# A change to a kernel

A Trainium2 kernel in Tile for eight cores. Each change is traced through the code before it is run; then its result is given, and at the end why.

## The inputs

From the reference program:

~~~python
D_MODEL = 1024
BATCH = 1
SEQ = 512
DEPTH = 2
GRID_W = 64
CTX_LEN = 256
N_MIXERS = 2
EXPAND = 2
E_WIDTH = EXPAND * D_MODEL
HEAD_K = 128
N_HEADS = E_WIDTH // HEAD_K
HEAD_V = E_WIDTH // N_HEADS
CHUNK = 16
CONV_W = 31
EPS = 1e-6
kernel_name = "hgrn2_conformer_hybrid_dit"
_first_inputs = setup_float32
_narrow_inputs = setup_float32
~~~

The reference program's inputs, by name, type and shape, before any split over the cores:

~~~text
x: bfloat16 [1, 512, 1024]
c: bfloat16 [1, 1024]
ctx: bfloat16 [1, 256, 1024]
c_ctx: bfloat16 [1024]
norm_g: bfloat16 [2, 1024]
ada_w: bfloat16 [2, 1024, 3072]
ada_b: bfloat16 [2, 3072]
hgrn_w_in: bfloat16 [1, 1024, 10240]
hgrn_lb_logits: bfloat16 [2, 1, 2048]
hgrn_norm_g: bfloat16 [1, 128]
hgrn_w_out: bfloat16 [1, 2048, 1024]
conv_w_in: bfloat16 [1, 1024, 6144]
conv_b_in: bfloat16 [1, 6144]
conv_dw: bfloat16 [1, 31, 2048]
conv_dw_b: bfloat16 [1, 2048]
conv_ln_g: bfloat16 [1, 2048]
conv_ln_b: bfloat16 [1, 2048]
conv_w_out: bfloat16 [1, 2048, 1024]
conv_b_out: bfloat16 [1, 1024]
final_norm_g: bfloat16 [1024]
~~~

## The kernel

This version passes the check below. Parts that the changes do not touch are left out, as marked.

~~~python
import concourse.bass as bass
import concourse.tile as tile
from concourse import mybir
from concourse.masks import make_identity
BF = mybir.dt.bfloat16
F32 = mybir.dt.float32
U16 = mybir.dt.uint16
AF = mybir.ActivationFunctionType
ALU = mybir.AluOpType
G8 = [list(range(8))]
EPS = 1e-6
T = 512
C = 256
TT = T + C
# ... lines 15 to 25 left out
def kernel(tc, ins, outs):
    nc = tc.nc
    def after(inst, *pre):
        for p in pre:
            tc.add_manual_dep(
                inst.ins, p.ins.name,
                mybir.DependencyInfo(mybir.DependencyClass.Sync, mybir.DependencyReason.DATA),
                reason="order",
            )
        return inst
    def bcast(dst, src, sem_n, pattern, kind="repeat"):
        with tc.collective(replica_groups=G8, shared_outs=[dst], sems=1) as cc:
            (recv,) = cc.sems
            inc = cc.remote_dma_broadcast_einops(dst, src, remote_sem=recv, **{kind: pattern})
            cc.wait_inc(recv, inc, acquire=[dst])
    pools = []
    def sb(name):
        p = tc.sbuf_pool(name=name, bufs=1)
        return p
# ... lines 45 to 74 stand in the diff
                return [nc.sync.dma_start(out=adaw[i][:, :, 256:384], in_=src[:, bass.ds(pid * 128 + 2048, 128)].rearrange(
                            "(k p) n -> p k n", p=128)),
                        nc.sync.dma_start(out=adab[i][:, 256:384],
                                          in_=ins["ada_b"][i:i + 1, bass.ds(pid * 128 + 2048, 128)])]
            return [nc.sync.dma_start(out=adaw[i][:, :, 0:256], in_=src[:, bass.ds(pid * 256, 256)].rearrange(
# ... lines 80 to 97 stand in the diff
                nc.tensor.transpose(out_ap, in_ap, idn)
            ppar = PA.tile([128, 32], BF, name="ppar")
            nc.tensor.transpose(ppar[:], par0[:, :], ident[0:32, 0:32])
            parT = W.tile([128, 32], F32, name="parT")
            nc.vector.tensor_copy(parT[:], ppar[:])
            ce = W.tile([128, 16], F32, name="ce")
            nc.scalar.activation(ce[:], parT[:, 0:16], AF.Exp, scale=-1.0)
            nc.vector.tensor_scalar(ce[:], ce[:], EMAX, 1.0, op0=ALU.min, op1=ALU.add)
# ... lines 106 to 109 left out
            def ada_mm(pa, i, js):
                for j in js:
                    for k in range(8):
                        nc.tensor.matmul(pa[:, j, :], lhsT=adaw[i][:, k, j * 128:(j + 1) * 128], rhs=cs[:, k, :],
                                         start=(k == 0), stop=False)
                    nc.tensor.matmul(pa[:, j, :], lhsT=adab[i][:, j * 128:(j + 1) * 128], rhs=ones[0:1, 0:2],
                                     start=False, stop=True)
            pa0 = PA.tile([128, 2, 2], F32, name="pa0")
            ada_mm(pa0, 0, (0, 1))
            m0 = W.tile([128, 2, 2], F32, name="ada_m0")
            cp0 = nc.vector.tensor_copy(m0[:], pa0[:])
# ... lines 121 to 180 stand in the diff
                pt = PA.tile([128, 8, 128], BF, name="pt", bufs=3)
                for k in range(8):
                    nc.tensor.transpose(pt[:, k, :], xt[n][:, k * 128:(k + 1) * 128], ident[:])
                if n % 2 == 0:
# ... lines 185 to 194 stand in the diff
                return PB.tile([128, w], dt, name="mm", bufs=3)
            def sigmoid_from(name, src_ps, w, srcs):
                e = S.tile([128, w], F32, name=f"e_{w}", bufs=2)
                lo = 0
                for ps, n in srcs:
                    nc.scalar.activation(e[:, lo:lo + n], ps, AF.Exp, scale=-1.0)
                    lo += n
                nc.vector.tensor_scalar(e[:], e[:], EMAX, None, op0=ALU.min)
                L = e
                nc.scalar.activation(L[:], e[:], AF.Ln, bias=1.0)
                f = S.tile([128, w], F32 if w == TT else BF, name=f"f_{w}", bufs=2)
                nc.scalar.activation(f[:], L[:], AF.Exp, scale=-1.0)
                return L, f
            def gemm_cm(j, h, lo, n):
                ps = mm_tile()
                for k in range(8):
                    nc.tensor.matmul(ps[:, 0:n], lhsT=win[:, k, j, h * 128:(h + 1) * 128], rhs=hT[:, k, lo:lo + n],
                                     start=(k == 0), stop=(k == 7))
                return ps
            vt = S.tile([128, 6, 256], BF, name="vt")
            def gemm_v():
                for n in range(6):
                    ps = mm_tile()
                    for k in range(8):
# ... lines 219 to 229 stand in the diff
                nc.gpsimd.memset(cb[:, 0:1], 0.0)
                nc.vector.tensor_tensor_scan(cb[:, 1:T + 1], onesf[:], L[:, 0:T], 0.0, op0=ALU.mult, op1=ALU.add)
                cc = S.tile([128, C + 1], F32, name="zcc", bufs=2)
                nc.gpsimd.memset(cc[:, 0:1], 0.0)
                nc.vector.tensor_tensor_scan(cc[:, 1:C + 1], onesf[:, 0:C], L[:, T:TT], 0.0, op0=ALU.mult, op1=ALU.add)
                kt = S.tile([128, C], BF, name="zkt", bufs=2)
                ex = S.tile([128, C], BF, name="zex", bufs=2)
                if d == 0:
                    ng = S.tile([128, 1], F32, name=f"ng{nm}")
# ... lines 239 to 243 left out
                ktp = PB.tile([128, 2, 128], BF, name="tp")
# ... lines 245 to 249 left out
                R = cb[:, o + 8:o + 8 + 31 * 16 + 1:16]
# ... lines 251 to 264 left out
                sl = {}
# ... lines 266 to 280 left out
                FA = S.tile([128, 176], F32, name="zFA", bufs=3)
# ... lines 282 to 287 left out
            def sig_mul(name, ps, scalar=None):
                L, sg = sigmoid_from(name, None, T, [(ps[:], T)])
                out = S.tile([128, T], BF, name=f"o_{name}")
                if scalar is None:
                    nc.vector.tensor_tensor(out[:], ps[:], sg[:], op=ALU.mult)
                else:
                    nc.vector.scalar_tensor_tensor(out[:], ps[:], scalar, sg[:], op0=ALU.mult, op1=ALU.mult)
                return out
            par1T = W.tile([128, 13], F32, name="par1T")
            def attend(h, d, fg, qs):
                nm = f"{h}{d}"
                kh, FA, sl = fg["kh"], fg["FA"], fg["sl"]
# ... lines 300 to 311 left out
                for lv in range(1, 5):
# ... lines 313 to 315 left out
                    for who, src, side in (("k", kh, 0 if d == 0 else 1), ("q", qh, 1 if d == 0 else 0)):
# ... lines 317 to 320 left out
                        ov = t[:].rearrange("p (a b c) -> p a b c", b=nb, c=16)
                        eng = nc.vector if lv < 3 else nc.gpsimd
# ... lines 323 to 326 left out
                nc.tensor.matmul(sc[:].rearrange("p a b -> p (a b)"), lhsT=zrow[:, 0:128], rhs=zrow[:], start=True, stop=False,
                                 skip_group_check=True)
# ... lines 329 to 344 left out
                for p in range(8):
                    n, base = p // 2, 64 * (p % 2)
                    so, to = (base, base + 32) if d == 0 else (base + 32, base)
                    nc.tensor.matmul(sc[so:so + 32, n, to:to + 32], lhsT=lev[1]["k"][:, 32 * p:32 * p + 32],
                                     rhs=lev[1]["q"][:, 32 * p:32 * p + 32], start=False, stop=False, skip_group_check=True,
                                     tile_position=(0, so))
# ... lines 351 to 354 left out
                hi = PB.tile([128, 2, 512], F32, name="hi")
# ... lines 356 to 367 left out
            def state(h, d, fg):
                ps = PB.tile([128, 128], F32, name="tp")
                for i in range(2):
                    nc.tensor.matmul(ps[:], lhsT=fg["ktT"][:, i, :], rhs=vt[:, 4 + i, h * 128:(h + 1) * 128],
                                     start=(i == 0), stop=(i == 1))
                s0 = S.tile([128, 128], BF, name=f"s0{h}{d}")
                nc.scalar.copy(s0[:], ps[:])
                return s0
            def readout(h, at, s0, gsil):
# ... lines 377 to 381 left out
                for d in range(2):
                    A, H = at[d]["A"], at[d]["H"]
                    for n in range(4):
                        seq.append((128 * n, 128, vs(n), A[:, n, :]))
                    for p in range(2):
                        s, t = (2 * p, 2 * p + 1) if d == 0 else (2 * p + 1, 2 * p)
                        seq.append((128 * t, 128, vs(s), H[:, 512 + 128 * p:640 + 128 * p]))
                    for i in range(2):
                        s, t = (i, 2) if d == 0 else (2 + i, 0)
                        seq.append((128 * t, 256, vs(s), H[:, 256 * i:256 * i + 256]))
# ... lines 392 to 423 stand in the diff
                nc.tensor.matmul(pa1[:, 3, :], lhsT=adaw[0][:, k, 256:384], rhs=cs[:, k, :], start=(k == 0), stop=False)
            nc.tensor.matmul(pa1[:, 3, :], lhsT=adab[0][:, 256:384], rhs=ones[0:1, 0:2], start=False, stop=True)
            m1 = W.tile([128, 4], F32, name="ada_m1")
# ... lines 427 to 489 stand in the diff
                    nc.tensor.matmul(po[:], lhsT=wo[:, 2 * r + h, :], rhs=yall[h][:, r, :],
                                     start=(h == 0 and r == 0), stop=(h == 1 and r == 7))
            nc.vector.scalar_tensor_tensor(x1b[:], po[:], m1[:, 3:4], xTm[:], op0=ALU.mult, op1=ALU.add)
            bcast(x1all[:], x1b[:], 1, "R p f -> S p R f")
            x1s = X.tile([128, T], BF, name="x1s")
            nc.scalar.activation(x1s[:], x1b[:], AF.Square)
            sp = PC.tile([128, 4], F32, name="c5")
            for n in range(4):
                nc.tensor.matmul(sp[:, n:n + 1], lhsT=x1s[:, n * 128:(n + 1) * 128], rhs=ones[:, 0:1], start=True, stop=True)
            ssp = X.tile([128, 4], F32, name="ssp")
            nc.vector.tensor_copy(ssp[:], sp[:])
            ssa = X.tile([128, 8, 4], F32, name="ssa")
            bcast(ssa[:], ssp[:], 1, "R p f -> S p R f")
            bcast(xr[:], x1b[:].rearrange("p (s c) -> p s c", c=64), 1, "R p S c -> S p R c", kind="rearrange")
            sst = X.tile([128, 4], F32, name="sst")
            nc.vector.tensor_reduce(sst[:], ssa[:].rearrange("p r n -> p n r"), axis=mybir.AxisListType.X, op=ALU.add)
# ... lines 506 to 562 stand in the diff
                c2 = X.tile([128, T], BF, name=f"c2{t}")
                nc.vector.tensor_tensor(c2[:], c[:], c[:], op=ALU.mult)
                for n in range(4):
                    for b, src in enumerate((c, c2)):
                        nc.tensor.matmul(st[:, n, b, t:t + 1], lhsT=src[:, n * 128:(n + 1) * 128], rhs=ones[:, 0:1],
                                         start=True, stop=True)
                cv.append(c)
            sts = X.tile([128, 4, 2], F32, name="sts")
            nc.vector.tensor_reduce(sts[:], st[:], axis=mybir.AxisListType.X, op=ALU.add)
# ... lines 572 to 574 left out
            nc.vector.tensor_reduce(stt[:].rearrange("p n b -> p (n b)"), sta[:].rearrange("p r f -> p f r"),
                                    axis=mybir.AxisListType.X, op=ALU.add)
# ... lines 577 to 582 left out
            nc.vector.tensor_scalar(var[:], var[:], 0.0, EPS, op0=ALU.max, op1=ALU.add)
            nhalf = X.tile([128, 4], F32, name="nhalf")
            nc.vector.memset(nhalf[:], -0.5)
            rsd = X.tile([128, 4], F32, name="rsd")
            nc.gpsimd.tensor_tensor(rsd[:], var[:], nhalf[:], op=ALU.pow)
# ... lines 588 to 599 stand in the diff
                lb.append(l)
            y2 = X.tile([128, 2, T], BF, name="y2")
            for t in range(2):
# ... lines 603 to 613 stand in the diff
            for s in range(8):
                pp = PE_.tile([128, 512], F32, name="pp", bufs=4)
                for t in range(2):
                    for c in range(2):
                        nc.tensor.matmul(pp[64 * c:64 * c + 64, :], lhsT=y2[:, t, 64 * s:64 * s + 64],
                                         rhs=cwg[:, t, 512 * c:512 * c + 512], start=(t == 0), stop=(t == 1),
                                         tile_position=(0, 64 * c), skip_group_check=True)
# ... lines 621 to 624 left out
            bcast(prt[:], part[:], 1, "R p S f -> S p R f", kind="rearrange")
            pf = PE_.tile([128, 512], F32, name="pf")
            for k in range(8):
                c, o = k // 4, (k % 4) * 128
                nc.tensor.matmul(pf[64 * c:64 * c + 64, o:o + 128], lhsT=xr[:, k, :], rhs=ident[:], start=(k % 4 == 0),
                                 stop=False, tile_position=(0, 64 * c), skip_group_check=True)
            for c in range(2):
                nc.tensor.matmul(pf[64 * c:64 * c + 64, :], lhsT=ones[0:1, 0:64], rhs=cbg[0:1, 512 * c:512 * c + 512],
# ... lines 633 to 658 stand in the diff
~~~

## The check

Each version is built for the chip and then run in the instruction-level simulator with its race detector on. The run must end, and the outputs must be finite and agree with the reference within bounds. A version can fail by a data race, a semaphore race, a deadlock, NaN or inf, wrong values, a read of memory that it has not written, or a refusal by the build. The simulator fills memory that was never written with NaN and refuses most reads of bytes that still belong to an earlier tile. Tile gives a tile its slot at its first write; tiles of one tag take their slots in the order in which the code first writes them, while other ready work may be reordered; a deadlock over slots is found when the kernel is built. The race detector takes semaphore waits and drains, with what follows from them, as order. Queue order serves between TensorE's matmuls and transposes, except in the row-tile case below; on another engine it does not order a compute instruction's write after an earlier compute instruction's read, whatever the distance. It also counts as data races, when nothing orders them, two engines on one PSUM bank and 32-partition quadrant, reads included; two matmuls from different row tiles of one tiling mode into one bank and quadrant; and two Pool instructions in which different Q7 cores both read or both write the same 16 partitions, the cores being counted from each operand's start partition. A wait on an engine's compute instruction covers its earlier compute instructions. Most reads of SBUF or PSUM bytes last written under another tensor's name are refused, padding included.

## Change 1, to the kernel above

~~~diff
--- before.py
+++ after.py
@@ -45,30 +45,19 @@
     with tc.sbuf_pool(name="w", bufs=1) as W:
         S_cm = tc.sbuf_pool(name="s", bufs=1)
         S = S_cm.__enter__()
+        xt = [S.tile([128, 1024], BF, name=f"xt{n}") for n in range(6)]
+        def load_x(n, eng):
+            src = ins["x"][0, n * 128:(n + 1) * 128, :] if n < 4 else ins["ctx"][0, (n - 4) * 128:(n - 3) * 128, :]
+            return eng.dma_start(out=xt[n][:], in_=src)
+        par0 = W.tile([32, 128], BF, name="par0")
+        adaw = [W.tile([128, 8, 384], BF, name=f"adaw{i}") for i in range(2)]
+        adab = [W.tile([1, 384], BF, name=f"adab{i}") for i in range(2)]
         pid = nc.sync.partition_id()
-        nc.scalar.preload_act_table_set("natural_log_exp_and_others")
-        ident = W.tile([128, 128], BF, name="ident")
-        make_identity(nc, ident[:])
-        ones = W.tile([128, 128], BF, name="ones")
-        nc.vector.memset(ones[:], 1.0)
-        onesf = W.tile([128, T], F32, name="onesf")
-        nc.gpsimd.memset(onesf[:], 1.0)
-        zrow = W.tile([1, 512], BF, name="zrow")
-        nc.vector.memset(zrow[:], 0.0)
-        epsc = W.tile([128, 1], F32, name="epsc")
-        nc.vector.memset(epsc[:], EPS)
-        mask = W.tile([128, 2, 128], BF, name="mask")
-        nc.gpsimd.memset(mask[:], 1.0)
-        nc.gpsimd.affine_select(out=mask[:, 0, :], in_=mask[:, 0, :], compare_op=ALU.is_ge, fill=0.0,
-                                base=0, pattern=[[1, 128]], channel_multiplier=-1)
-        nc.gpsimd.affine_select(out=mask[:, 1, :], in_=mask[:, 1, :], compare_op=ALU.is_ge, fill=0.0,
-                                base=0, pattern=[[-1, 128]], channel_multiplier=1)
-        par0 = W.tile([32, 128], BF, name="par0")
+        load_x(0, nc.scalar)
+        load_x(1, nc.scalar)
         nc.scalar.dma_start(out=par0[0:8, :], in_=ins["c"][0, :].rearrange("(k p) -> k p", p=128))
         nc.scalar.dma_start(out=par0[8:16, :], in_=ins["c_ctx"][:].rearrange("(k p) -> k p", p=128))
         nc.scalar.dma_start(out=par0[16:32, :], in_=ins["norm_g"][:, :].rearrange("l (k p) -> (l k) p", p=128))
-        adaw = [W.tile([128, 8, 384], BF, name=f"adaw{i}") for i in range(2)]
-        adab = [W.tile([1, 384], BF, name=f"adab{i}") for i in range(2)]
         def load_ada(i, gate):
             src = ins["ada_w"][i]
             if gate:
@@ -80,18 +69,31 @@
                         "(k p) n -> p k n", p=128)),
                     nc.sync.dma_start(out=adab[i][:, 0:256], in_=ins["ada_b"][i:i + 1, bass.ds(pid * 256, 256)])]
         load_ada(0, False)
-        xt = []
-        for n in range(6):
-            t = S.tile([128, 1024], BF, name=f"xt{n}")
-            if n < 4:
-                nc.scalar.dma_start(out=t[:], in_=ins["x"][0, n * 128:(n + 1) * 128, :])
-            xt.append(t)
+        load_x(2, nc.sync)
+        load_x(3, nc.sync)
         win = S.tile([128, 8, 5, 256], BF, name="win")
         def load_win(j):
             return nc.sync.dma_start(
                 out=win[:, :, j, :],
                 in_=ins["hgrn_w_in"][0, :, bass.ds(pid * 256 + j * 2048, 256)].rearrange("(k p) n -> p k n", p=128))
         load_win(2)
+        nc.scalar.preload_act_table_set("natural_log_exp_and_others")
+        ident = W.tile([128, 128], BF, name="ident")
+        make_identity(nc, ident[:])
+        ones = W.tile([128, 128], BF, name="ones")
+        nc.vector.memset(ones[:], 1.0)
+        epsc = W.tile([128, 1], F32, name="epsc")
+        nc.vector.memset(epsc[:], EPS)
+        zrow = W.tile([1, 512], BF, name="zrow")
+        nc.vector.memset(zrow[:], 0.0)
+        onesf = W.tile([128, T], F32, name="onesf")
+        nc.gpsimd.memset(onesf[:], 1.0)
+        mask = W.tile([128, 2, 128], BF, name="mask")
+        nc.gpsimd.memset(mask[:], 1.0)
+        nc.gpsimd.affine_select(out=mask[:, 0, :], in_=mask[:, 0, :], compare_op=ALU.is_ge, fill=0.0,
+                                base=0, pattern=[[1, 128]], channel_multiplier=-1)
+        nc.gpsimd.affine_select(out=mask[:, 1, :], in_=mask[:, 1, :], compare_op=ALU.is_ge, fill=0.0,
+                                base=0, pattern=[[-1, 128]], channel_multiplier=1)
         pm = [None, None]
         with tc.psum_pool(name="psA", bufs=1) as PA:
             def transpose_to(out_ap, in_ap, idn):
@@ -121,60 +123,54 @@
             al0 = W.tile([128, 8, 2, 2], F32, name="ada_all0")
             bcast(al0[:], m0[:], 1, "R p a b -> S p R a b")
             for n in range(4, 6):
-                after(nc.scalar.dma_start(out=xt[n][:], in_=ins["ctx"][0, (n - 4) * 128:(n - 3) * 128, :]), cp0)
-            gs0 = W.tile([128, 2, 8], F32, name="gs0")
-            sh0 = W.tile([128, 2, 8], F32, name="sh0")
-            for a in range(2):
-                rd = nc.vector.tensor_copy(sh0[:, a, :].rearrange("p (r j) -> p r j", j=2), al0[:, 0:4, 0:2, a])
-                nc.vector.scalar_tensor_tensor(
-                    gs0[:, a, :].rearrange("p (r j) -> p r j", j=2), al0[:, 4:8, 0:2, a], 1.0,
-                    parT[:, 16:24].rearrange("p (r j) -> p r j", j=2), op0=ALU.add, op1=ALU.mult)
-            gathered0 = rd
+                after(load_x(n, nc.sync), cp0)
             for j in (3, 1, 0, 4):
-                after(load_win(j), gathered0)
+                after(load_win(j), cp0)
             for inst in load_ada(1, False) + load_ada(1, True) + load_ada(0, True):
-                after(inst, gathered0)
+                after(inst, cp0)
             xcol = W.tile([128, 4, 128], BF, name="xcol")
             after(nc.sync.dma_start(out=xcol[:], in_=ins["x"][0, :, bass.ds(pid * 128, 128)].rearrange(
-                "(n p) d -> p n d", p=128)), gathered0)
+                "(n p) d -> p n d", p=128)), cp0)
             wo = W.tile([128, 16, 128], BF, name="wo")
-            after(nc.sync.dma_start(out=wo[:], in_=ins["hgrn_w_out"][0].rearrange("(k p) n -> p k n", p=128)), gathered0)
+            after(nc.sync.dma_start(out=wo[:], in_=ins["hgrn_w_out"][0].rearrange("(k p) n -> p k n", p=128)), cp0)
             par1 = W.tile([16, 128], BF, name="par1")
             for j in range(3):
                 after(nc.sync.dma_start(out=par1[2 * j:2 * j + 2, :], in_=ins["conv_b_in"][0, bass.ds(
-                    pid * 256 + j * 2048, 256)].rearrange("(k p) -> k p", p=128)), gathered0)
+                    pid * 256 + j * 2048, 256)].rearrange("(k p) -> k p", p=128)), cp0)
             for j, nm in enumerate(("conv_dw_b", "conv_ln_g", "conv_ln_b")):
                 after(nc.scalar.dma_start(out=par1[6 + 2 * j:8 + 2 * j, :],
-                                          in_=ins[nm][0, :].rearrange("(k p) -> k p", p=128)), gathered0)
-            after(nc.scalar.dma_start(out=par1[12:13, :], in_=ins["hgrn_norm_g"][0:1, :]), gathered0)
+                                          in_=ins[nm][0, :].rearrange("(k p) -> k p", p=128)), cp0)
+            after(nc.scalar.dma_start(out=par1[12:13, :], in_=ins["hgrn_norm_g"][0:1, :]), cp0)
             dwg = W.tile([8, 4, 256], BF, name="dwg")
             nc.gpsimd.memset(dwg[:], 0.0)
             for q in range(4):
                 n = 8 if q < 3 else 7
-                after(nc.scalar.dma_start(out=dwg[0:n, q, :], in_=ins["conv_dw"][0, q:31:4, :]), gathered0)
+                after(nc.scalar.dma_start(out=dwg[0:n, q, :], in_=ins["conv_dw"][0, q:31:4, :]), cp0)
             cwin = W.tile([128, 8, 3, 256], BF, name="cwin")
             for j in (0, 1, 2):
                 after(nc.sync.dma_start(out=cwin[:, :, j, :], in_=ins["conv_w_in"][0, :, bass.ds(
-                    pid * 256 + j * 2048, 256)].rearrange("(k p) n -> p k n", p=128)), gathered0)
+                    pid * 256 + j * 2048, 256)].rearrange("(k p) n -> p k n", p=128)), cp0)
             cwo = W.tile([128, 2, 1024], BF, name="cwo")
-            after(nc.sync.dma_start(out=cwo[:], in_=ins["conv_w_out"][0].rearrange("(k p) n -> p k n", p=128)), gathered0)
+            after(nc.sync.dma_start(out=cwo[:], in_=ins["conv_w_out"][0].rearrange("(k p) n -> p k n", p=128)), cp0)
             cbo = W.tile([1, 1024], BF, name="cbo")
-            after(nc.sync.dma_start(out=cbo[:], in_=ins["conv_b_out"][0:1, :]), gathered0)
+            after(nc.sync.dma_start(out=cbo[:], in_=ins["conv_b_out"][0:1, :]), cp0)
             fgb = W.tile([128, 512], BF, name="fgb")
             for c in range(2):
                 after(nc.sync.dma_start(out=fgb[c * 64:(c + 1) * 64, :], in_=ins["final_norm_g"][
-                    c * 512:(c + 1) * 512].partition_broadcast(64)), gathered0)
-            xnT = S.tile([128, 8, TT], BF, name="xnT")
+                    c * 512:(c + 1) * 512].partition_broadcast(64)), cp0)
             hT = S.tile([128, 8, TT], BF, name="hT")
+            xnT = hT
             ssq = W.tile([128, 6], F32, name="ssq")
             rs0 = W.tile([128, 6], F32, name="rs0")
             junk = [S.tile([128, 1024], BF, name="junk")] * 2
-            for n in range(6):
-                if n % 2 == 0:
-                    nc.scalar.activation(junk[0][:], xt[n][:], AF.Square, accum_out=ssq[:, n:n + 1])
+            def x_stage(n, dep=None):
+                if n % 2 == 0 or n == 3:
+                    i = nc.scalar.activation(junk[0][:], xt[n][:], AF.Square, accum_out=ssq[:, n:n + 1])
                 else:
-                    nc.vector.scalar_tensor_tensor(junk[1][:], xt[n][:], 1.0, xt[n][:], op0=ALU.mult, op1=ALU.mult,
-                                                   accum_out=ssq[:, n:n + 1])
+                    i = nc.vector.scalar_tensor_tensor(junk[1][:], xt[n][:], 1.0, xt[n][:], op0=ALU.mult, op1=ALU.mult,
+                                                       accum_out=ssq[:, n:n + 1])
+                if dep is not None:
+                    after(i, dep)
                 nc.scalar.activation(rs0[:, n:n + 1], ssq[:, n:n + 1], AF.Ln, scale=1.0 / 1024, bias=epsc[:])
                 nc.scalar.activation(rs0[:, n:n + 1], rs0[:, n:n + 1], AF.Exp, scale=-0.5)
                 nc.vector.tensor_scalar(xt[n][:], xt[n][:], rs0[:, n:n + 1], None, op0=ALU.mult)
@@ -185,10 +181,24 @@
                     nc.vector.tensor_copy(xnT[:, :, n * 128:(n + 1) * 128], pt[:])
                 else:
                     nc.scalar.copy(xnT[:, :, n * 128:(n + 1) * 128], pt[:])
-            for a, lo, hi in ((0, 0, T), (1, T, TT)):
-                for k in range(8):
-                    nc.vector.tensor_scalar(hT[:, k, lo:hi], xnT[:, k, lo:hi], gs0[:, a, k:k + 1], sh0[:, a, k:k + 1],
-                                            op0=ALU.mult, op1=ALU.add)
+            for n in range(4):
+                x_stage(n)
+            gs0 = W.tile([128, 2, 8], F32, name="gs0")
+            sh0 = W.tile([128, 2, 8], F32, name="sh0")
+            for a in range(2):
+                rd = nc.vector.tensor_copy(sh0[:, a, :].rearrange("p (r j) -> p r j", j=2), al0[:, 0:4, 0:2, a])
+                nc.vector.scalar_tensor_tensor(
+                    gs0[:, a, :].rearrange("p (r j) -> p r j", j=2), al0[:, 4:8, 0:2, a], 1.0,
+                    parT[:, 16:24].rearrange("p (r j) -> p r j", j=2), op0=ALU.add, op1=ALU.mult)
+            gathered0 = rd
+            for k in range(8):
+                lastmod = nc.vector.tensor_scalar(hT[:, k, 0:T], xnT[:, k, 0:T], gs0[:, 0, k:k + 1], sh0[:, 0, k:k + 1],
+                                                  op0=ALU.mult, op1=ALU.add)
+            for n in range(4, 6):
+                x_stage(n, rd)
+            for k in range(8):
+                nc.vector.tensor_scalar(hT[:, k, T:TT], xnT[:, k, T:TT], gs0[:, 1, k:k + 1], sh0[:, 1, k:k + 1],
+                                        op0=ALU.mult, op1=ALU.add)
         yall = [W.tile([128, 8, T], BF, name=f"yall{h}") for h in range(2)]
         with tc.psum_pool(name="psB", bufs=1) as PB:
             def mm_tile(dt=F32, w=512):
@@ -219,11 +229,18 @@
                         nc.tensor.matmul(ps[:, 0:256], lhsT=hT[:, k, n * 128:(n + 1) * 128], rhs=win[:, k, 1, :],
                                          start=(k == 0), stop=(k == 7))
                     nc.scalar.copy(vt[:, n, :], ps[:, 0:256])
-            def forget(h, d):
+            def gemm_z(h):
+                ls = [gemm_cm(2 + d, h, 0, T) for d in range(2)]
+                pc = mm_tile()
+                for d in range(2):
+                    for k in range(8):
+                        nc.tensor.matmul(pc[:, d * C:d * C + C], lhsT=win[:, k, 2 + d, h * 128:(h + 1) * 128],
+                                         rhs=hT[:, k, T:TT], start=(k == 0), stop=(k == 7))
+                return [(ls[d], pc[:, d * C:d * C + C]) for d in range(2)]
+            def forget(h, d, zs):
                 nm = f"{h}{d}"
-                psl = gemm_cm(2 + d, h, 0, T)
-                psc = gemm_cm(2 + d, h, T, C)
-                L, f = sigmoid_from(nm, None, TT, [(psl[:], T), (psc[:, 0:C], C)])
+                psl, psc = zs[d]
+                L, f = sigmoid_from(nm, None, TT, [(psl[:], T), (psc, C)])
                 k = S.tile([128, TT], BF, name="zk", bufs=2)
                 nc.gpsimd.tensor_scalar(k[:], f[:], -1.0, 1.0, op0=ALU.mult, op1=ALU.add)
                 cb = S.tile([128, T + 1], F32, name="zcb", bufs=3)
@@ -392,32 +409,94 @@
                 for i, (lo, n, l, r) in enumerate(seq):
                     nc.tensor.matmul(po[:, lo:lo + n], lhsT=l, rhs=r, start=(i == 0), stop=(i == len(seq) - 1),
                                      skip_group_check=True)
-                sq = S.tile([128, T], BF, name=f"sq{h}")
+                sq = S.tile([128, T], BF, name="sqo")
                 nc.scalar.activation(sq[:], po[:], AF.Square)
                 ss = mm_tile()
                 nc.tensor.matmul(ss[:], lhsT=ones[:], rhs=sq[:], start=True, stop=True)
-                lr = S.tile([128, T], F32, name=f"lr{h}")
+                lr = S.tile([128, T], F32, name="lro")
                 nc.scalar.activation(lr[:], ss[:], AF.Ln, scale=1.0 / 128, bias=epsc[:])
-                rr = S.tile([128, T], BF, name=f"rr{h}")
+                rr = S.tile([128, T], BF, name="rro")
                 nc.scalar.activation(rr[:], lr[:], AF.Exp, scale=-0.5)
-                y1 = S.tile([128, T], BF, name=f"y1{h}")
+                y1 = S.tile([128, T], BF, name="y1o")
                 nc.vector.tensor_tensor(y1[:], rr[:], gsil[:], op=ALU.mult)
                 y = S.tile([128, T], BF, name=f"y{h}")
                 nc.vector.tensor_tensor(y[:], po[:], y1[:], op=ALU.mult)
                 bcast(yall[h][:], y[:], 1, "R p f -> S p R f")
+            cw = W.tile([128, 64, 32], BF, name="cw")
+            upad = W.tile([128, 2, 772], BF, name="upad")
+            nc.gpsimd.memset(upad[:], 0.0)
+            cwg = W.tile([128, 2, 1024], BF, name="cwg")
+            cbg = W.tile([1, 1024], BF, name="cbg")
+            xTm = W.tile([128, T], BF, name="xTm")
+            b1 = W.tile([128, 6], F32, name="b1")
+            pair = W.tile([128, 128], F32, name="pair")
+            def prep1():
+                dwp = PB.tile([128, 8, 8], F32, name="tp")
+                for q in range(4):
+                    for u in range(8):
+                        nc.tensor.matmul(dwp[32 * q:32 * q + 32, u, :], lhsT=dwg[:, q, 32 * u:32 * u + 32],
+                                         rhs=ident[0:8, 0:8], start=True, stop=True, tile_position=(0, 32 * q),
+                                         skip_group_check=True)
+                dwT = W.tile([128, 64], BF, name="dwT")
+                nc.vector.tensor_copy(dwT[:], dwp[:].rearrange("p u g -> p (u g)"))
+                i32 = W.tile([128, 32], BF, name="i32")
+                with nc.allow_low_precision("sum of four disjoint 0/1 blocks"):
+                    nc.vector.tensor_reduce(i32[:], ident[:].rearrange("p (a c) -> p c a", c=32),
+                                            axis=mybir.AxisListType.X, op=ALU.add)
+                nc.gpsimd.tensor_tensor(cw[:], i32[:].unsqueeze(1).to_broadcast([128, 64, 32]),
+                                        dwT[:].unsqueeze(2).to_broadcast([128, 64, 32]), op=ALU.mult)
+                for a in range(2):
+                    for b in range(2):
+                        nc.gpsimd.tensor_copy(pair[64 * a:64 * a + 64, 64 * b:64 * b + 64],
+                                              ident[64 * a:64 * a + 64, 64 * a:64 * a + 64])
+                gs1 = W.tile([128, 8], F32, name="gs1")
+                sh1 = W.tile([128, 8], BF, name="sh1")
+                nc.vector.tensor_copy(sh1[:].rearrange("p (r j) -> p r j", j=2), al1[:, 0:4, 0:2])
+                nc.vector.scalar_tensor_tensor(gs1[:].rearrange("p (r j) -> p r j", j=2), al1[:, 4:8, 0:2], 1.0,
+                                               parT[:, 24:32].rearrange("p (r j) -> p r j", j=2), op0=ALU.add, op1=ALU.mult)
+                pb = PB.tile([128, 6], F32, name="tp")
+                for j in range(3):
+                    for t in range(2):
+                        for k in range(8):
+                            nc.tensor.matmul(pb[:, 2 * j + t:2 * j + t + 1], lhsT=cwin[:, k, j, t * 128:(t + 1) * 128],
+                                             rhs=sh1[:, k:k + 1], start=(k == 0), stop=(k == 7))
+                nc.vector.tensor_tensor(b1[:], pb[:], par1T[:, 0:6], op=ALU.add)
+                for k in range(8):
+                    nc.gpsimd.tensor_scalar(cwin[:, k, :, :], cwin[:, k, :, :], gs1[:, k:k + 1], None, op0=ALU.mult)
+                g2d = S.tile([128, 8, 128], BF, name="junk")
+                nc.gpsimd.tensor_tensor(g2d[:], ident[:].unsqueeze(1).to_broadcast([128, 8, 128]),
+                                        al1[:, :, 2:3].to_broadcast([128, 8, 128]), op=ALU.mult)
+                for c in range(2):
+                    g2p = mm_tile()
+                    nc.tensor.matmul(g2p[:], lhsT=ones[:], rhs=g2d[:, 4 * c:4 * c + 4, :].rearrange("p a b -> p (a b)"),
+                                     start=True, stop=True)
+                    for t in range(2):
+                        nc.vector.tensor_tensor(cwg[:, t, c * 512:(c + 1) * 512], g2p[:], cwo[:, t, c * 512:(c + 1) * 512],
+                                                op=ALU.mult)
+                    nc.vector.tensor_tensor(cbg[:, c * 512:(c + 1) * 512], g2p[0:1, :], cbo[:, c * 512:(c + 1) * 512],
+                                            op=ALU.mult)
+                xcp = PB.tile([128, 4, 128], BF, name="tp")
+                for n in range(4):
+                    nc.tensor.transpose(xcp[:, n, :], xcol[:, n, :], ident[:])
+                nc.vector.tensor_copy(xTm[:].rearrange("p (n c) -> p n c", c=128), xcp[:])
             fg = {}
             at = {}
             s0 = {}
-            fg[0, 0] = forget(0, 0)
-            fg[0, 1] = forget(0, 1)
+            z0 = gemm_z(0)
+            fg[0, 0] = forget(0, 0, z0)
+            fg[0, 1] = forget(0, 1, z0)
             gemm_v()
             p1 = PB.tile([128, 16], BF, name="tp")
             nc.tensor.transpose(p1[:, 0:13], par1[0:13, :], ident[0:13, 0:13])
             nc.vector.tensor_copy(par1T[:], p1[:, 0:13])
             q0 = sig_mul("q0", gemm_cm(0, 0, 0, T))
-            for d in range(2):
-                at[0, d] = attend(0, d, fg[0, d], q0)
-                s0[0, d] = state(0, d, fg[0, d])
+            z1 = gemm_z(1)
+            at[0, 0] = attend(0, 0, fg[0, 0], q0)
+            s0[0, 0] = state(0, 0, fg[0, 0])
+            fg[1, 0] = forget(1, 0, z1)
+            at[0, 1] = attend(0, 1, fg[0, 1], q0)
+            s0[0, 1] = state(0, 1, fg[0, 1])
+            fg[1, 1] = forget(1, 1, z1)
             pa1 = PB.tile([128, 4, 2], F32, name="tp")
             ada_mm(pa1, 1, (0, 1, 2))
             for k in range(8):
@@ -427,63 +506,23 @@
             nc.vector.tensor_copy(m1[:], pa1[:, :, 0])
             al1 = W.tile([128, 8, 3], F32, name="ada_al1")
             bcast(al1[:], m1[:, 0:3], 1, "R p a -> S p R a")
-            fg[1, 0] = forget(1, 0)
-            fg[1, 1] = forget(1, 1)
             q1 = sig_mul("q1", gemm_cm(0, 1, 0, T))
             g0 = sig_mul("g0", gemm_cm(4, 0, 0, T), par1T[:, 12:13])
             readout(0, [at[0, 0], at[0, 1]], [s0[0, 0], s0[0, 1]], g0)
+            g1 = sig_mul("g1", gemm_cm(4, 1, 0, T), par1T[:, 12:13])
             for d in range(2):
                 at[1, d] = attend(1, d, fg[1, d], q1)
                 s0[1, d] = state(1, d, fg[1, d])
-            g1 = sig_mul("g1", gemm_cm(4, 1, 0, T), par1T[:, 12:13])
             readout(1, [at[1, 0], at[1, 1]], [s0[1, 0], s0[1, 1]], g1)
+            prep1()
         S_cm.__exit__(None, None, None)
         X_cm = tc.sbuf_pool(name="x", bufs=1, reuse_waits="tile")
         X = X_cm.__enter__()
         x1b = X.tile([128, T], BF, name="x1b")
         x1all = X.tile([128, 8, T], BF, name="x1all")
         xr = X.tile([128, 8, 64], BF, name="xr")
-        upad = X.tile([128, 2, 772], BF, name="upad")
-        ush = X.tile([128, 8, 768], BF, name="ush")
-        nc.gpsimd.memset(upad[:], 0.0)
+        ush = X.tile([128, 8, 736], BF, name="ush")
         with tc.psum_pool(name="psC", bufs=1) as PC:
-            gs1 = X.tile([128, 8], F32, name="gs1")
-            sh1 = X.tile([128, 8], F32, name="sh1")
-            nc.vector.tensor_copy(sh1[:].rearrange("p (r j) -> p r j", j=2), al1[:, 0:4, 0:2])
-            nc.vector.scalar_tensor_tensor(gs1[:].rearrange("p (r j) -> p r j", j=2), al1[:, 4:8, 0:2], 1.0,
-                                           parT[:, 24:32].rearrange("p (r j) -> p r j", j=2), op0=ALU.add, op1=ALU.mult)
-            dwp = PC.tile([128, 8, 8], F32, name="c1")
-            for q in range(4):
-                for u in range(8):
-                    nc.tensor.matmul(dwp[32 * q:32 * q + 32, u, :], lhsT=dwg[:, q, 32 * u:32 * u + 32], rhs=ident[0:8, 0:8],
-                                     start=True, stop=True, tile_position=(0, 32 * q), skip_group_check=True)
-            dwT = X.tile([128, 64], BF, name="dwT")
-            nc.vector.tensor_copy(dwT[:], dwp[:].rearrange("p u g -> p (u g)"))
-            i32 = X.tile([128, 32], BF, name="i32")
-            with nc.allow_low_precision("sum of four disjoint 0/1 blocks"):
-                nc.vector.tensor_reduce(i32[:], ident[:].rearrange("p (a c) -> p c a", c=32), axis=mybir.AxisListType.X,
-                                        op=ALU.add)
-            cw = X.tile([128, 64, 32], BF, name="cw")
-            nc.gpsimd.tensor_tensor(cw[:], i32[:].unsqueeze(1).to_broadcast([128, 64, 32]),
-                                    dwT[:].unsqueeze(2).to_broadcast([128, 64, 32]), op=ALU.mult)
-            g2d = X.tile([128, 8, 128], BF, name="g2d")
-            nc.gpsimd.tensor_tensor(g2d[:], ident[:].unsqueeze(1).to_broadcast([128, 8, 128]),
-                                    al1[:, :, 2:3].to_broadcast([128, 8, 128]), op=ALU.mult)
-            cwg = X.tile([128, 2, 1024], BF, name="cwg")
-            cbg = X.tile([1, 1024], BF, name="cbg")
-            for c in range(2):
-                g2p = PC.tile([128, 512], F32, name="c2")
-                nc.tensor.matmul(g2p[:], lhsT=ones[:], rhs=g2d[:, 4 * c:4 * c + 4, :].rearrange("p a b -> p (a b)"),
-                                 start=True, stop=True)
-                for t in range(2):
-                    nc.vector.tensor_tensor(cwg[:, t, c * 512:(c + 1) * 512], g2p[:], cwo[:, t, c * 512:(c + 1) * 512],
-                                            op=ALU.mult)
-                nc.vector.tensor_tensor(cbg[:, c * 512:(c + 1) * 512], g2p[0:1, :], cbo[:, c * 512:(c + 1) * 512], op=ALU.mult)
-            xcp = PC.tile([128, 4, 128], BF, name="c3")
-            for n in range(4):
-                nc.tensor.transpose(xcp[:, n, :], xcol[:, n, :], ident[:])
-            xTm = X.tile([128, T], BF, name="xTm")
-            nc.vector.tensor_copy(xTm[:].rearrange("p (n c) -> p n c", c=128), xcp[:])
             po = PC.tile([128, T], F32, name="c4")
             for h in range(2):
                 for r in range(8):
@@ -506,57 +545,64 @@
             nc.scalar.activation(sst[:], sst[:], AF.Ln, scale=1.0 / 1024, bias=epsc[:])
             nc.scalar.activation(sst[:], sst[:], AF.Exp, scale=-0.5)
             rd1 = X.tile([128, 4, 128], BF, name="rd1")
-            for n in range(4):
-                nc.vector.tensor_scalar(rd1[:, n, :], ident[:], sst[:, n:n + 1], None, op0=ALU.mult)
+            nc.vector.tensor_tensor(rd1[:], ident[:].unsqueeze(1).to_broadcast([128, 4, 128]),
+                                    sst[:].unsqueeze(2).to_broadcast([128, 4, 128]), op=ALU.mult)
             rp = PC.tile([128, T], F32, name="c6")
             nc.tensor.matmul(rp[:], lhsT=ones[:], rhs=rd1[:].rearrange("p a b -> p (a b)"), start=True, stop=True)
-            rb = X.tile([128, T], BF, name="rb")
+            rb = X.tile([128, T], F32, name="rb")
             rbc = nc.scalar.copy(rb[:], rp[:])
-            after(nc.scalar.preload_act_table_set("sigmoid_and_others"), rbc)
+            after(nc.scalar.preload_act_table_set("silu_and_others"), rbc)
         with tc.psum_pool(name="psD", bufs=1) as PD:
-            h2 = X.tile([128, 8, T], BF, name="h2")
-            for k in range(8):
-                nc.vector.tensor_tensor(h2[:, k, :], x1all[:, k, :], rb[:], op=ALU.mult)
-                nc.vector.tensor_scalar(h2[:, k, :], h2[:, k, :], gs1[:, k:k + 1], sh1[:, k:k + 1], op0=ALU.mult, op1=ALU.add)
-            pm = {}
-            for j, t in ((0, 0), (1, 0), (0, 1), (1, 1)):
-                pm[j, t] = PD.tile([128, T], F32, name=f"pm{j}{t}")
-            for k in range(8):
-                for j, t in ((0, 0), (1, 0), (0, 1), (1, 1)):
-                    nc.tensor.matmul(pm[j, t][:], lhsT=cwin[:, k, j, t * 128:(t + 1) * 128], rhs=h2[:, k, :],
+            b1h = X.tile([128, 2], F32, name="b1h")
+            nc.vector.tensor_scalar(b1h[:], b1[:, 2:4], 0.5, None, op0=ALU.mult)
+            def gemm1(j, t):
+                ps = PD.tile([128, T], F32, name="g", bufs=3)
+                for k in range(8):
+                    nc.tensor.matmul(ps[:], lhsT=cwin[:, k, j, t * 128:(t + 1) * 128], rhs=x1all[:, k, :],
                                      start=(k == 0), stop=(k == 7))
+                return ps
+            def scaled(ps, name):
+                o = X.tile([128, T], F32, name=name)
+                nc.vector.tensor_tensor(o[:], ps[:], rb[:], op=ALU.mult)
+                return o
+            def replicate(t, uv):
+                for j in range(4):
+                    pr = PD.tile([128, 2, 512], F32, name="rep", bufs=2)
+                    for b in range(2):
+                        for q in range(4):
+                            nc.tensor.matmul(pr[32 * q:32 * q + 32, b, 0:368], lhsT=ident[:, 32 * j:32 * j + 32],
+                                             rhs=uv[:, 4 * b:4 * b + 4, q:q + 92], start=True, stop=True,
+                                             tile_position=(0, 32 * q), skip_group_check=True)
+                    o = ush[:, 4 * t + j, :].rearrange("p (b f) -> p b f", b=2)
+                    if j % 2 == 0:
+                        nc.vector.tensor_copy(o, pr[:, :, 0:368])
+                    else:
+                        nc.scalar.copy(o, pr[:, :, 0:368])
             for t in range(2):
-                sg = X.tile([128, T], BF, name=f"sg{t}")
-                nc.scalar.activation(sg[:], pm[1, t][:], AF.Sigmoid, bias=par1T[:, 2 + t:3 + t])
+                tg = scaled(gemm1(1, t), f"tg{t}")
+                th = X.tile([128, T], BF, name=f"th{t}")
+                nc.scalar.activation(th[:], tg[:], AF.Tanh, scale=0.5, bias=b1h[:, t:t + 1])
+                nc.vector.tensor_scalar(th[:], th[:], 0.5, 0.5, op0=ALU.mult, op1=ALU.add)
+                ta = scaled(gemm1(0, t), f"ta{t}")
                 uv = upad[:, t, 0:768].rearrange("p (r w) -> p r w", w=96)
-                nc.vector.scalar_tensor_tensor(uv[:, :, 15:79], pm[0, t][:].rearrange("p (r w) -> p r w", w=64),
-                                               par1T[:, t:t + 1], sg[:].rearrange("p (r w) -> p r w", w=64),
-                                               op0=ALU.add, op1=ALU.mult)
-                for q in range(4):
-                    for j in range(4):
-                        eng = nc.sync if j % 2 == 0 else nc.scalar
-                        eng.dma_start(out=ush[32 * q:32 * q + 32, 4 * t + j, :],
-                                      in_=upad[32 * j:32 * j + 32, t, q:q + 768])
-            gsil = []
-            for t in range(2):
-                pg = PD.tile([128, T], F32, name=f"pg{t}")
-                for k in range(8):
-                    nc.tensor.matmul(pg[:], lhsT=cwin[:, k, 2, t * 128:(t + 1) * 128], rhs=h2[:, k, :],
-                                     start=(k == 0), stop=(k == 7))
-                sg = X.tile([128, T], BF, name=f"sgg{t}")
-                nc.scalar.activation(sg[:], pg[:], AF.Sigmoid, bias=par1T[:, 4 + t:5 + t])
+                nc.vector.scalar_tensor_tensor(uv[:, :, 15:79], ta[:].rearrange("p (r w) -> p r w", w=64), b1[:, t:t + 1],
+                                               th[:].rearrange("p (r w) -> p r w", w=64), op0=ALU.add, op1=ALU.mult)
+                replicate(t, uv)
+            def gate1(t):
+                tq = scaled(gemm1(2, t), f"tq{t}")
                 gt = X.tile([128, T], BF, name=f"gt{t}")
-                nc.vector.scalar_tensor_tensor(gt[:], pg[:], par1T[:, 4 + t:5 + t], sg[:], op0=ALU.add, op1=ALU.mult)
-                gsil.append(gt)
+                nc.scalar.activation(gt[:], tq[:], AF.Silu, bias=b1[:, 4 + t:5 + t])
+                return gt
+            gsil = [gate1(0), gate1(1)]
             cv = []
             st = PD.tile([128, 4, 2, 2], F32, name="st")
             for t in range(2):
-                pc = PD.tile([128, T], F32, name=f"pm0{t}")
+                pc = PD.tile([128, T], F32, name="g", bufs=3)
                 for g in range(8):
                     for j in range(4):
                         u = 4 * t + j
                         nc.tensor.matmul(pc[32 * j:32 * j + 32, :], lhsT=cw[:, 8 * u + g, :],
-                                         rhs=ush[:, u, :].rearrange("p (r w) -> p r w", w=96)[:, :, 4 * g:4 * g + 64],
+                                         rhs=ush[:, u, :].rearrange("p (r w) -> p r w", w=92)[:, :, 4 * g:4 * g + 64],
                                          start=(g == 0), stop=(g == 7), tile_position=(0, 32 * j), skip_group_check=True)
                 c = X.tile([128, T], BF, name=f"cv{t}")
                 nc.scalar.activation(c[:], pc[:], AF.Identity, bias=par1T[:, 6 + t:7 + t])
@@ -588,12 +634,12 @@
             mr = X.tile([128, 4], F32, name="mr")
             nc.vector.tensor_tensor(mr[:], mean[:], rsd[:], op=ALU.mult)
             rdl = X.tile([128, 2, 4, 128], BF, name="rdl")
-            for n in range(4):
-                nc.vector.tensor_scalar(rdl[:, 0, n, :], ident[:], rsd[:, n:n + 1], None, op0=ALU.mult)
-                nc.vector.tensor_scalar(rdl[:, 1, n, :], ident[:], mr[:, n:n + 1], None, op0=ALU.mult)
+            for b, v in enumerate((rsd, mr)):
+                nc.vector.tensor_tensor(rdl[:, b, :, :], ident[:].unsqueeze(1).to_broadcast([128, 4, 128]),
+                                        v[:].unsqueeze(2).to_broadcast([128, 4, 128]), op=ALU.mult)
             lb = []
             for b in range(2):
-                pl = PD.tile([128, T], F32, name=f"pm1{b}")
+                pl = PD.tile([128, T], F32, name="g", bufs=3)
                 nc.tensor.matmul(pl[:], lhsT=ones[:], rhs=rdl[:, b, :, :].rearrange("p a b -> p (a b)"), start=True, stop=True)
                 l = X.tile([128, T], BF, name=f"lb{b}")
                 nc.scalar.copy(l[:], pl[:])
@@ -603,11 +649,9 @@
                 n1 = X.tile([128, T], BF, name=f"n1{t}")
                 nc.vector.tensor_tensor(n1[:], cv[t][:], lb[0][:], op=ALU.mult)
                 nc.vector.tensor_tensor(n1[:], n1[:], lb[1][:], op=ALU.subtract)
-                nc.vector.tensor_scalar(n1[:], n1[:], par1T[:, 8 + t:9 + t], par1T[:, 10 + t:11 + t], op0=ALU.mult, op1=ALU.add)
-                sg = X.tile([128, T], BF, name=f"sgl{t}")
-                nc.scalar.activation(sg[:], n1[:], AF.Sigmoid)
-                nc.vector.tensor_tensor(n1[:], n1[:], gsil[t][:], op=ALU.mult)
-                nc.vector.tensor_tensor(y2[:, t, :], n1[:], sg[:], op=ALU.mult)
+                sl = X.tile([128, T], BF, name=f"sl{t}")
+                nc.scalar.activation(sl[:], n1[:], AF.Silu, scale=par1T[:, 8 + t:9 + t], bias=par1T[:, 10 + t:11 + t])
+                nc.vector.tensor_tensor(y2[:, t, :], sl[:], gsil[t][:], op=ALU.mult)
         part = X.tile([128, 8, 512], BF, name="part")
         prt = X.tile([128, 8, 512], BF, name="prt")
         with tc.psum_pool(name="psE", bufs=1) as PE_:
@@ -633,26 +677,22 @@
                                  start=False, stop=False, tile_position=(0, 64 * c), skip_group_check=True)
             for r in range(8):
                 nc.tensor.matmul(pf[:], lhsT=ident[:], rhs=prt[:, r, :], start=False, stop=(r == 7), skip_group_check=True)
-            xf = X.tile([128, 512], F32, name="xf")
-            nc.vector.tensor_copy(xf[:], pf[:])
             fj = X.tile([128, 512], BF, name="fj")
             fs = X.tile([128, 1], F32, name="fs")
             nc.scalar.activation(fj[:], pf[:], AF.Square, accum_out=fs[:])
-            pair = X.tile([128, 128], F32, name="pair")
-            for a in range(2):
-                for b in range(2):
-                    nc.vector.tensor_copy(pair[64 * a:64 * a + 64, 64 * b:64 * b + 64], ident[64 * a:64 * a + 64, 64 * a:64 * a + 64])
             fp = PE_.tile([128, 1], F32, name="fp")
             nc.tensor.matmul(fp[:], lhsT=pair[:], rhs=fs[:], start=True, stop=True)
             fv = X.tile([128, 1], F32, name="fv")
             nc.vector.tensor_scalar(fv[:], fp[:], 1.0 / 1024, EPS, op0=ALU.mult, op1=ALU.add)
             fr = X.tile([128, 1], F32, name="fr")
             nc.gpsimd.tensor_tensor(fr[:], fv[:], nhalf[:, 0:1], op=ALU.pow)
-            fin = X.tile([128, 512], BF, name="fin")
-            nc.vector.scalar_tensor_tensor(fin[:], xf[:], fr[:], fgb[:], op0=ALU.mult, op1=ALU.mult)
-            fall = X.tile([128, 8, 512], BF, name="fall")
-            bcast(fall[:], fin[:], 1, "R p f -> S p R f")
             ov = outs[0][0].rearrange("(r p) (c f) -> c p r f", p=64, f=512)
-            nc.sync.dma_start(out=ov[0], in_=fall[0:64, :, :])
-            nc.scalar.dma_start(out=ov[1], in_=fall[64:128, :, :])
+            for f in range(2):
+                fin = X.tile([128, 256], BF, name=f"fin{f}")
+                nc.vector.scalar_tensor_tensor(fin[:], pf[:, 256 * f:256 * f + 256], fr[:], fgb[:, 256 * f:256 * f + 256],
+                                               op0=ALU.mult, op1=ALU.mult)
+                fall = X.tile([128, 8, 256], BF, name=f"fall{f}")
+                bcast(fall[:], fin[:], 1, "R p f -> S p R f")
+                nc.sync.dma_start(out=ov[0, :, :, 256 * f:256 * f + 256], in_=fall[0:64, :, :])
+                nc.scalar.dma_start(out=ov[1, :, :, 256 * f:256 * f + 256], in_=fall[64:128, :, :])
         X_cm.__exit__(None, None, None)
~~~

### Trace

1. Hunks in order.
 - Startup: `xt` becomes a list allocated first. `load_x` on scalar and sync. Constants move after the loads.
 - The gates of later DMAs change from `gathered0` to `cp0`. `xnT = hT`. `x_stage` is split 4 + 2, the last two gated by `rd`.
 - `gemm_z` fills three "mm" slots. `forget` takes `zs`.
 - `sqo`, `lro`, `rro`, `y1o` are shared by both heads.
 - `prep1` moves the second layer's preparation into PB ("tp", "mm", S tag "junk") and W. `pair` is now copied on Pool.
 - Heads are interleaved: `z1` before `attend(0, 0)`, and `g1` before `attend(1, d)`.
 - PD: tags "g" (3), "rep" (2, two banks each), `st`. `ush` has width 736. Tanh and Silu replace Sigmoid.
 - Tail: `pf` is read directly, and the output goes in two halves.

2. Startup. All six `xt` are written by `load_x`: 0 and 1 on scalar, 2 and 3 on sync, 4 and 5 after `cp0`. `ident` is made before the `ppar` transpose. Moving the gate to `cp0` removes a wait on the gathered data. The moved DMAs write `win`, `adaw`, `xcol`, `cwin` and others, none of which is `al0`, so nothing depended on the old gate for data. The `dwg` memset still precedes its DMAs as a tracked dependency.

3. Does `xnT = hT` mix values? Trip n=0 writes columns 0:128 of all k, and n=3 writes 384:512. The in-place `hT[:, k, 0:T]` multiply comes next. Trips 4 and 5 write 512:768, then that range is modulated with `gs0[:, 1, ...]`. Input and output coincide exactly, and the ranges are disjoint. `rd` precedes its dependents in code, so no cycle arises.

4. `gemm_z`: can its three "mm" slots block? For z0: ls[0], ls[1], pc fill slots 0, 1, 2. `forget(0,0)` and `forget(0,1)` release them before `gemm_v` needs one. For z1 the three are held across `attend(0,0)`, `state(0,0)`, `forget(1,0)` and `attend(0,1)`. The printed tiles there are "tp" and "hi". The allocation of `sc` is in lines left out, though its use as `"p a b -> p (a b)"` does not match the `[128, w]` of `mm_tile`. No printed line takes a fourth slot. In `pc`, group d=0 finishes at k=7 before d=1 starts on columns 256:512. The second start clears bits and not data, as the Trainium skill's PSUM page states, so both halves survive.

5. The other rotating tags. The third `zk` is written in `forget(1,0)`, after the code of `attend(0,0)`. `zFA` and `zcb` have three slots with two heads live. `sqo` to `y1o` repeat only in `readout(1)`, after `readout(0)`'s readers. No printed order needs a later release first.

6. `prep1` arithmetic. `pb` uses the unscaled `cwin`, and the scaling by `gs1` comes afterwards in code, a tracked write-after-read. Then rb·(W·gs1)ᵀx1 + (Wᵀsh1 + b) equals the former result. Columns 2j+t match `b1[:, 2:4]` for j=1 and `4 + t` for j=2. `g2d` takes "junk" at 2048 bytes, equal to the old shape, and is written whole.

7. Space. W gains cw 4096, upad 3088, cwg 4096, cbg 2048, xTm 1024, pair 512 and under 300 of small tiles, about 15.1 KB. S loses 12288 for `xnT` and 5120 for the shared readout tiles. The joint growth is negative.

8. PD banks: 3 + 2·2 + 1 = 8, exactly all. `replicate`: N = 4·92 = 368. At q=3 the slice is 3:95 of 96, inside the zeroed `upad` rows. The four quadrants fill `pr[:, :, 0:368]`, and only that part is read. In `ush`, 8·92 = 736. The conv at g=7 reads 28:92, so every read is written. Column tiles differ but the row tile is the same (K=128), so there is no row-tile clash.

9. Gates: 0.5·tanh(0.5x + 0.5b) + 0.5 is the sigmoid, with `b1h` halved. Silu with scale and bias computes the former product. Which functions `silu_and_others` holds the Trainium skill does not say.

10. Tail. `pf` is read by ACT Square and then by VectorE. Tile orders two engines on one bank, and `fr` depends on the Square through `fs`. Output slices 0:256 and 256:512 cover each row half.

11. `pair` on Pool. The quoted line is `nc.gpsimd.tensor_copy(pair[64 * a:64 * a + 64, 64 * b:64 * b + 64],`, reading `ident[64 * a:64 * a + 64, ...]`. For a=0, cores 0 to 3 take partitions 0:64. For a=1 both operands start at 64, so counted from the start partition core 0 takes 64:80 and core 3 takes 112:128. `g2d`, also on Pool, reads `ident[:]` from partition 0, so core 4 takes 64:80. Different cores therefore read the same 16 partitions of `ident`, which the check counts as a race unless ordered.

12. Is there a wait between them? Between the two in code stand eight `cwin` multiplies, which wait for the `pb` matmuls and for `gs1` on VectorE. Neither depends on `pair`, so their waits say nothing about the copies' completion. `g2d` waits for `al1` and for the old "junk" readers, again not for `pair`. Both touch `ident` only as readers, so no data dependency asks for a semaphore. The `cw` multiply before the copies is similar: its core 4 writes partitions 64:80 of `cw`, core 0 then writes 64:80 of `pair`, and `pair` needs no result of `cw`. The Trainium skill's GPSIMD page says consecutive Pool instructions are no barrier between the cores. The removed version made these copies on VectorE, where this could not arise. Whether the builder adds an order of its own for such pairs is not printed.

13. Weighing. Values, slots, banks and written bytes close on the printed lines. The standing fault is the Pool copy of `pair` with a=1 against the full-partition Pool reads of `ident` in `g2d`, with no wait from one to the other. It does not depend on values and would be reported in the run. The forecast is a data race; the remaining doubt is an ordering supplied by the builder.

Verdict before the run: it fails with a data race (chance of passing: 42 in 100).

### Result

The version passed the check.

## Why change 1 passed

A near version was refused by the build:

~~~text
ValueError: Not enough space for pool "s" with 146.15625 kb per partition, max_allocated=0 in MemoryType.SB. There was 132.25 kb per partition left
Pool allocated at kernel.py:66
~~~

From that version to this one (the hunks that bear on the fault; 6 others are left out):

~~~diff
--- before.py
+++ after.py
@@ -159,6 +159,6 @@
                 after(nc.sync.dma_start(out=fgb[c * 64:(c + 1) * 64, :], in_=ins["final_norm_g"][
                     c * 512:(c + 1) * 512].partition_broadcast(64)), cp0)
-            xnT = S.tile([128, 8, TT], BF, name="xnT")
             hT = S.tile([128, 8, TT], BF, name="hT")
+            xnT = hT
             ssq = W.tile([128, 6], F32, name="ssq")
             rs0 = W.tile([128, 6], F32, name="rs0")
@@ -410,13 +410,13 @@
                     nc.tensor.matmul(po[:, lo:lo + n], lhsT=l, rhs=r, start=(i == 0), stop=(i == len(seq) - 1),
                                      skip_group_check=True)
-                sq = S.tile([128, T], BF, name=f"sq{h}")
+                sq = S.tile([128, T], BF, name="sqo")
                 nc.scalar.activation(sq[:], po[:], AF.Square)
                 ss = mm_tile()
                 nc.tensor.matmul(ss[:], lhsT=ones[:], rhs=sq[:], start=True, stop=True)
-                lr = S.tile([128, T], F32, name=f"lr{h}")
+                lr = S.tile([128, T], F32, name="lro")
                 nc.scalar.activation(lr[:], ss[:], AF.Ln, scale=1.0 / 128, bias=epsc[:])
-                rr = S.tile([128, T], BF, name=f"rr{h}")
+                rr = S.tile([128, T], BF, name="rro")
                 nc.scalar.activation(rr[:], lr[:], AF.Exp, scale=-0.5)
-                y1 = S.tile([128, T], BF, name=f"y1{h}")
+                y1 = S.tile([128, T], BF, name="y1o")
                 nc.vector.tensor_tensor(y1[:], rr[:], gsil[:], op=ALU.mult)
                 y = S.tile([128, T], BF, name=f"y{h}")
~~~

The easiest break was SBUF space. Pools W and S are open together, and the change now puts `cw`, `upad`, `cwg`, `cbg`, `xTm` and `pair` in W: 14864 bytes, or 15128 with `b1`, `dwT`, `i32`, `gs1` and `sh1`, before any padding.

The near version's message states the rule that decides it: pool "s" needed 146.15625 kb where 132.25 kb was left, a shortfall of 13.90625 kb.

Two S changes close the gap. `xnT = hT` removes a [128, 8, 768] bf16 tile, 12 kb. The names "sqo", "lro", "rro" and "y1o" let both heads share one slot each, saving 1 + 2 + 1 + 1 = 5 kb. Together that is 17 kb, so by count S needs 129.15625 kb and 3.09375 kb remains. The alias alone would leave 134.15625 kb, still too much; the shared names alone would leave 141.15625 kb (both counts, not run).

The alias keeps the values because each `tensor_scalar` reads and writes the same slice, `hT[:, k, 0:T]` or `hT[:, k, T:TT]`. The shared names keep them because Tile holds a slot's next write until the earlier tile's readers are done.

The pass also shows that no race was reported between the Pool copies of `pair` and the `g2d` product. The printed lines do not show what orders them.

The trace in hindsight. Steps 12 and 13 went wrong. Step 12 found no data dependency between `nc.gpsimd.tensor_copy(pair[64 * a:64 * a + 64, 64 * b:64 * b + 64],` and the `g2d` product, and step 13 took that for the absence of any order.

The core count in step 11 stands, and the hazard it describes is real on trn2. Unchecked were the waits that Tile emits and the place where it puts the copies. They need only `ident`, and other ready work may be reordered, so code order does not fix their neighbours. Step 12 itself said an order from the builder "is not printed"; that should have kept the suspicion open, not made it the verdict. Step 13's "would be reported in the run" was unsupported.

Step 7 reached the right place, and its figures hold: about 15.1 thousand bytes gained against 17408 saved. It did not say that the fit needs the alias and the shared names together. The printed tile shapes show that the 5120 bytes alone would not pay for W's growth.

Two smaller slips did not change the verdict. Step 4 holds all three z1 slots through `attend(0,1)`, but on the printed lines `ls[0]` is last read in `forget(1,0)`. Step 12 speaks of old "junk" readers, but the printed lines only write `junk`, so `g2d` waits for those writers.

To carry over. When a change moves tiles into a pool that stays open beside another, add the bytes gained in one to the bytes freed in the other, and check that each aliased or shared tile is rewritten in place or only after its last reader. A missing data dependency between two Pool instructions under Tile leaves a race possible, and does not establish one.
